# A change to a kernel

A Trainium2 kernel in raw Bass. Each change is traced through the code before it is run; then its result is given, and at the end why.

## The inputs

From the reference program:

~~~python
D_MODEL = 1024
BATCH = 1
SEQ = 256
DEPTH = 1
M_HEADS = 4
M_DQK = 128
M_DV = 128
M_CHUNK = 64
CONV_W = 4
F_HEADS = 8
F_DH = 64
Q_BLOCK = 128
N_EXPERTS = 32
TOP_K = 4
D_FF = D_MODEL
SWIGLU_ALPHA = 1.702
SWIGLU_LIMIT = 7.0
MOE_BLOCK = 256
DN_ALPHA = (2.0 * DEPTH) ** 0.25
DN_BETA = (8.0 * DEPTH) ** -0.25
LN_EPS = 1e-5
M_W = M_HEADS * M_DV
F_W = F_HEADS * F_DH
MQK_W = 2 * M_HEADS * M_DQK
MQK_OFF = 0
MV_OFF = MQK_OFF + MQK_W
MO_OFF = MV_OFF + M_W
MI_OFF = MO_OFF + M_W
MF_OFF = MI_OFF + M_HEADS
FQ_OFF = MF_OFF + M_HEADS
FK_OFF = FQ_OFF + F_W
FV_OFF = FK_OFF + F_W
FF_OFF = FV_OFF + F_W
GM_OFF = FF_OFF + F_HEADS
GF_OFF = GM_OFF + D_MODEL
IN_COLS = GF_OFF + D_MODEL
SPLIT_IDX = (MV_OFF, MO_OFF, MI_OFF, MF_OFF, FQ_OFF, FK_OFF, FV_OFF, FF_OFF, GM_OFF, GF_OFF)
kernel_name = "hybrid_mlstm_fox_moe_deepnorm"
_drawn_inputs = setup_inputs
def setup_inputs(seed: int = 0) -> dict:
    key = jax.random.key(seed)
    ks = jax.random.split(key, 20)
    L, D, E, F = DEPTH, D_MODEL, N_EXPERTS, D_FF
    def nrm(k, shape, scale):
        return jax.random.normal(k, shape, jnp.float32) * scale
    col_scale = np.ones((IN_COLS,), np.float32)
    col_scale[MV_OFF:MV_OFF + M_W] = DN_BETA
    col_scale[FV_OFF:FV_OFF + F_W] = DN_BETA
    b_off = np.zeros((IN_COLS,), np.float32)
    b_off[MF_OFF:MF_OFF + M_HEADS] = np.linspace(3.0, 6.0, M_HEADS)
    b_off[FF_OFF:FF_OFF + F_HEADS] = np.linspace(1.0, 5.0, F_HEADS)
    x = nrm(ks[0], (BATCH, SEQ, D), 1.0)
    w_in = nrm(ks[1], (L, D, IN_COLS), D ** -0.5) * jnp.asarray(col_scale)
    b_in = nrm(ks[2], (L, IN_COLS), 0.02) + jnp.asarray(b_off)
    m_conv_w = nrm(ks[3], (L, CONV_W, MQK_W), CONV_W ** -0.5)
    m_conv_b = nrm(ks[4], (L, MQK_W), 0.02)
    m_norm_g = 1.0 + nrm(ks[5], (L, M_W), 0.02)
    w_bm = nrm(ks[6], (L, M_W, D), DN_BETA * M_W ** -0.5)
    w_bf = nrm(ks[7], (L, F_W, D), DN_BETA * F_W ** -0.5)
    w_o = nrm(ks[8], (L, D, D), DN_BETA * D ** -0.5)
    ln1_g = 1.0 + nrm(ks[9], (L, D), 0.02)
    ln1_b = nrm(ks[10], (L, D), 0.02)
    w_router = nrm(ks[11], (L, D, E), D ** -0.5)
    b_router = nrm(ks[12], (L, E), 0.01)
    w_gu = nrm(ks[13], (L, E, D, 2 * F), DN_BETA * D ** -0.5)
    b_gu = nrm(ks[14], (L, E, 2 * F), 0.02)
    w_dn = nrm(ks[15], (L, E, F, D), DN_BETA * F ** -0.5)
    b_dn = nrm(ks[16], (L, E, D), 0.02)
    ln2_g = 1.0 + nrm(ks[17], (L, D), 0.02)
    ln2_b = nrm(ks[18], (L, D), 0.02)
    return {"x": x, "w_in": w_in, "b_in": b_in, "m_conv_w": m_conv_w, "m_conv_b": m_conv_b,
            "m_norm_g": m_norm_g, "w_bm": w_bm, "w_bf": w_bf, "w_o": w_o,
            "ln1_g": ln1_g, "ln1_b": ln1_b, "w_router": w_router, "b_router": b_router,
            "w_gu": w_gu, "b_gu": b_gu, "w_dn": w_dn, "b_dn": b_dn,
            "ln2_g": ln2_g, "ln2_b": ln2_b}
def setup_inputs(seed=0):
    import zlib
    import numpy as np
    out = dict(_drawn_inputs(seed))
    spreads = {}
    factors = {'m_conv_b': 8.0,
     'm_norm_g': 31.057,
     'b_router': 6.943,
     'b_gu': 8.0,
     'b_dn': 6.31,
     'ln2_g': 23.808,
     'ln2_b': 24.01,
     'w_bf': 3.361}
    for name, (base, spread) in spreads.items():
        noise = np.random.default_rng([zlib.crc32(name.encode()), seed]).standard_normal(out[name].shape)
        drawn = base * np.exp(spread * noise) if base else spread * noise
        out[name] = __import__('jax').numpy.asarray(drawn.astype(out[name].dtype))
    for name, factor in factors.items():
        out[name] = (out[name] * factor).astype(out[name].dtype)
    return out
~~~

## The kernel

This version passes the check below. Parts that the changes do not touch are left out, as marked.

~~~python
from contextlib import ExitStack
import concourse.bass as bass
# ... lines 3 to 8 stand in the diff
ACT = mybir.ActivationFunctionType
AX = mybir.AxisListType
P = 128
D = 1024
T = 256
TT = T // P
KC = D // P
M_HEADS, M_D = 4, 128
F_HEADS, F_D = 8, 64
# ... lines 18 to 27 left out
NEG = -1e30
# ... lines 29 to 42 stand in the diff
    ["N0", "V0"], ["B2", "V1"], ["N1", "V2"], ["B3", "V3"], ["N2"], ["N3"], [], [], [], [], [], [],
]
PARAM_ROWS = dict(mqk=0, mo=8, fq=12, fk=16, gm=20, gf=28, cw=36, cb=68, ng=76)
N_PARAM = 80
def build(nc, x, w_in, b_in, m_conv_w, m_conv_b, m_norm_g, w_bm, w_bf, w_o, ln1_g, ln1_b,
          w_router, b_router, w_gu, b_gu, w_dn, b_dn, ln2_g, ln2_b, out):
    with ExitStack() as ctx:
        def sb(name, shape, dt=F32):
            return ctx.enter_context(nc.sbuf_tensor(name, shape, dt))
# ... lines 52 to 68 stand in the diff
        maskT = sb("maskT", [P, P], BF16)
        maskS = sb("maskS", [P, P], BF16)
        identb = sb("identb", [P, P], BF16)
        ones_b = sb("ones_b", [P, P], BF16)
        below = sb("below", [P, P], BF16)
        upto3 = sb("upto3", [32, 3, 32], BF16)
        start64 = sb("start64", [32, 32], BF16)
# ... lines 76 to 88 stand in the diff
        fkz = fk_words.rearrange("p (b t) -> p b t", t=T)
        ln_g, ln_b = fk_words[:, 0:D], fk_words[:, D:2 * D]
        moe_at = at[0]
# ... lines 92 to 97 stand in the diff
        sel = take(F_HEADS * P).rearrange("p (h m) -> p h m", m=P)
# ... lines 99 to 105 stand in the diff
        wg = p_words[:, 0:KC * 96].rearrange("p (c n) -> p c n", n=96)
        d_words = take(4 * 384)
        dec = d_words[:, 0:768].rearrange("p (b n) -> p b n", n=384)
        ptm = d_words[:, 768:1536].rearrange("p (b n) -> p b n", n=384)
        param_raw = d_words[0:N_PARAM, 0:P]
        tmp_rows = d_words[0:64, 512:512 + 4 * T].rearrange("p (k t) -> p k t", t=T)
        hml_words = take(1024)
        hml = hml_words.rearrange("p (a h d) -> p a h d", a=TT, h=M_HEADS)
        cv = hml_words[:, 0:512].rearrange("p (b t) -> p b t", t=T)
        sg_c = hml_words[:, 512:1024].rearrange("p (b t) -> p b t", t=T)
        ones256 = sg_c[0:64, 0, :]
        rowpack, rowM, rowF = take(T), take(T), take(T)
        upad = take(2 * (T + 4)).rearrange("p (b t) -> p b t", b=2)
        small = take(256)
        negmax = small[:, 0:32]
# ... lines 121 to 124 left out
        hrstd = small[:, 144:152]
# ... lines 126 to 129 left out
        colT = take(TT * 64).rearrange("p (a r) -> p a r", a=TT)
        em = take(8).rearrange("p (a h) -> p a h", a=TT)
        assert at[0] <= ARENA, at[0]
        at[0] = moe_at
# ... lines 134 to 143 left out
        at[0] = route_at
# ... lines 145 to 175 left out
        items_end = sb("items_end", [1, E], I32)
        last_item = sb("last_item", [1, E], I32)
        x_in = sem("x_in"); wg_in = sem("wg_in"); par_in = sem("par_in"); gb_in = sem("gb_in")
# ... lines 179 to 196 stand in the diff
        hf_sb = sem("hf_sb"); dec_sb = sem("dec_sb"); ptm_sb = sem("ptm_sb"); num_sb = sem("num_sb")
        hvar = sem("hvar"); hstd = sem("hstd"); hn_sb = sem("hn_sb"); gates_sig = sem("gates_sig"); hm_sb = sem("hm_sb")
        y_sb = sem("y_sb"); var1 = sem("var1"); std1 = sem("std1"); h1_sb = sem("h1_sb")
        hT_v = sem("hT_v"); hT_a = sem("hT_a"); lgmax = sem("lgmax"); gexp_sb = sem("gexp_sb")
        mask_sb = sem("mask_sb"); nb_sb = sem("nb_sb"); gpg_sb = sem("gpg_sb"); gpgT_sb = sem("gpgT_sb"); own_sb = sem("own_sb")
        tables = sem("tables")
        v_chain = sem("v_chain"); a_chain = sem("a_chain")
        pick_sb = sem("pick_sb"); gated_sb = sem("gated_sb"); selb_sb = sem("selb_sb")
        glu_sb = sem("glu_sb"); sig_sb = sem("sig_sb"); act_sb = sem("act_sb"); moe_v = sem("moe_v")
        xg_sb = sem("xg_sb"); actT_sb = sem("actT_sb"); gatedT_sb = sem("gatedT_sb"); ydn_sb = sem("ydn_sb")
        var2 = sem("var2"); std2 = sem("std2"); fin_sb = sem("fin_sb")
        def chunks(w):
            return w.rearrange("(c p) n -> p c n", p=P)
        def rows(v):
            return v.rearrange("(r p) -> r p", p=P)
        win = w_in[0]
        bin_ = b_in[0]
        block = ctx.enter_context(nc.Block())
        @block.sync
# ... lines 216 to 221 stand in the diff
                sp.dma_start(gbias[dst:dst + n, :], bin_[src:src + n].rearrange("(p a) -> p a", a=1)).then_inc(gb_in, 16)
            for name, src in (("mqk", bin_[MQK:MQK + 1024]), ("mo", bin_[MO:MO + 512]), ("fq", bin_[FQ:FQ + 1024]),
                              ("gm", bin_[GM:GM + 2048]), ("cw", m_conv_w[0].rearrange("j n -> (j n)")),
                              ("cb", m_conv_b[0]), ("ng", m_norm_g[0])):
# ... lines 226 to 243 stand in the diff
            for tt in range(TT):
                sp.dma_start(vm[:, tt, :, 0:M_D], bin_[MV:MV + 512].rearrange("(a h d) -> a h d", a=1, h=M_HEADS)
# ... lines 246 to 265 stand in the diff
                        w_gu[0][bass.ds(e, 1), k * P:(k + 1) * P, :].rearrange("a p n -> p (a n)")
                    sp.dma_start(slot[k], src).then_inc(slot_in[k], 16)
                else:
                    f0 = (k - GU_SLOTS) * 2 * P
# ... lines 270 to 280 stand in the diff
                for k in range(RING):
                    sp.wait_ge(released, last * RING + (k + 1))
                    load_slot(k, e)
            sp.wait_ge(h1_sb, 2 * TT)
            sp.dma_start(ln_g, ln2_g[0:1, :].to_broadcast([P, D])).then_inc(ln2_in, 16)
            sp.dma_start(ln_b, ln2_b[0:1, :].to_broadcast([P, D])).then_inc(ln2_in, 16)
            for tt in range(TT):
                sp.wait_ge(fin_sb, tt + 1)
# ... lines 289 to 293 left out
            def link(ins):
                count[0] += 1
                ins.then_inc(pool_chain, 1)
                pool.wait_ge(pool_chain, count[0])
# ... lines 298 to 353 left out
        def _(pe):
# ... lines 355 to 361 left out
            pe.wait_ge(consts, 1)
            pe.wait_ge(x_in, 16 * TT)
# ... lines 364 to 406 stand in the diff
                    pe.wait_ge(proj_sb, 12)
                    pe.wait_ge(rows_sb, 1)
                    pe.wait_ge(consts, 2)
                    pe.wait_ge(col_sb, 1)
# ... lines 411 to 453 left out
            def numerators(hd):
# ... lines 455 to 462 left out
                pe.matmul(o[:, T:T + M_D + 1], w[:, P:T], vm[:, 0, hd, :], start=True, stop=False)
                pe.matmul(o[:, T:T + M_D + 1], w[:, T:T + P], vm[:, 1, hd, :], start=False, stop=True).then_inc(N_ps, 1)
            kinds = {"S": scores, "T": turn, "V": values, "B": decay, "N": numerators}
# ... lines 466 to 504 stand in the diff
                for g in range(2):
# ... lines 506 to 609 left out
        def _(sc):
            count = [0]
            def link(ins):
# ... lines 613 to 631 stand in the diff
                if b >= 2:
# ... lines 633 to 643 stand in the diff
                sc.wait_ge(max_sb, u + 1)
                if u >= 2:
                    sc.wait_ge(T_ps, u - 1)
                for j in range(len(heads)):
                    last = sc.activation(pr[:, u % 2, j * n:(j + 1) * n], bank[2 + u % 2][:, j * n:(j + 1) * n], ACT.Exp,
                                         bias=negmax[:, 4 * u + j:4 * u + j + 1],
                                         accum_out=rsum[:, 4 * u + j:4 * u + j + 1])
                last.then_inc(exp_sb, 1)
            def decay_exp(hd):
                sc.wait_ge(B_ps, hd + 1)
                if hd >= 2:
                    sc.wait_ge(ptm_sb, hd - 1)
# ... lines 656 to 672 stand in the diff
            for tt in range(TT):
                sc.wait_ge(hT_ps, 2 * tt + 2)
                sc.copy(hT[:, 4:8, tt * P:(tt + 1) * P], bank[5 + 2 * tt][:, :].rearrange("p (c t) -> p c t", t=P)).then_inc(hT_a, 1)
            for tt in range(TT):
                sc.wait_ge(lgmax, tt + 1)
                sc.activation(gexp[:, tt, :], lg[:, tt, :], ACT.Exp, bias=ntop[:, tt:tt + 1]).then_inc(gexp_sb, 1)
# ... lines 679 to 684 left out
            with sc.Fori(0, n) as i:
# ... lines 686 to 691 left out
                sc.wait_ge(released, i * RING + RING)
                sc.copy(ydn, bank[2][:, :]).then_inc(ydn_sb, 1)
            sc.wait_ge(var2, 1)
            sc.activation(lrstd, lrstd, ACT.Sqrt).then_inc(std2, 1)
        @block.vector
        def _(v):
            count = [0]
            def link(ins):
# ... lines 700 to 726 stand in the diff
                    v.wait_ge(qk_sb, b - 1)
                cw = PARAM_ROWS["cw"]
                u, o = upad[:, b % 2, :], cv[:, b % 2, :]
# ... lines 730 to 737 left out
            def silu(b):
                v.wait_ge(csig, b + 1)
                v.scalar_tensor_tensor(out=qk[:, b, :], in0=cv[:, b % 2, :], scalar=1.0 if b < 4 else M_D ** -0.5,
# ... lines 741 to 770 stand in the diff
                v.wait_ge(S_ps, u + 1)
                link(v.tensor_reduce(negmax[:, 4 * u:4 * u + k],
                                     bank[2 + u % 2][:, :].rearrange("p (k n) -> p k n", k=k), AX.X, ALU.max))
                v.tensor_scalar(negmax[:, 4 * u:4 * u + k], negmax[:, 4 * u:4 * u + k], -1.0, None, ALU.mult).then_inc(max_sb, 1)
# ... lines 775 to 818 left out
            dest = [mo[:, b, :] for b in range(4)] + [gm[:, b, :] for b in range(8)] + [gf[:, b, :] for b in range(8)]
            pcol = [8 + b for b in range(4)] + [20 + b for b in range(8)] + [28 + b for b in range(8)]
# ... lines 821 to 830 stand in the diff
                    link(v.reciprocal(hrstd, hrstd))
                    for tt in range(TT):
                        for hd in range(M_HEADS):
                            j = tt * M_HEADS + hd
# ... lines 835 to 853 stand in the diff
# ... lines 854 to 856 left out
            for tt in range(TT):
                for j in range(2):
                    v.wait_ge(mix_ps, 2 * tt + j + 1)
# ... lines 860 to 993 left out
~~~

## The check

Each version is built for the chip and then run in the instruction-level simulator with its race detector on. The run must end, and the outputs must be finite and agree with the reference within bounds. A version can fail by a data race, a semaphore race, a deadlock, NaN or inf, wrong values, a read of memory that it has not written, or a refusal by the build. The simulator fills memory that was never written with NaN and refuses most reads of bytes that still belong to an earlier tile. The race detector takes semaphore waits and drains, with what follows from them, as order. Queue order serves between TensorE's matmuls and transposes, except in the row-tile case below; on another engine it does not order a compute instruction's write after an earlier compute instruction's read, whatever the distance. It also counts as data races, when nothing orders them, two engines on one PSUM bank and 32-partition quadrant, reads included; two matmuls from different row tiles of one tiling mode into one bank and quadrant; and two Pool instructions in which different Q7 cores both read or both write the same 16 partitions, the cores being counted from each operand's start partition. A wait on an engine's compute instruction covers its earlier compute instructions. Most reads of SBUF or PSUM bytes last written under another tensor's name are refused, padding included.

## Change 1, to the kernel above

~~~diff
--- before.py
+++ after.py
@@ -3,6 +3,7 @@
 from concourse import mybir
 F32 = mybir.dt.float32
 BF16 = mybir.dt.bfloat16
+F32R = mybir.dt.float32r
 I32 = mybir.dt.int32
 U32 = mybir.dt.uint32
 ALU = mybir.AluOpType
@@ -29,14 +30,30 @@
 MQK, MV, MO, MI, MF, FQ, FK, FV, FF, GM, GF = 0, 1024, 1536, 2048, 2052, 2056, 2568, 3080, 3592, 3600, 4624
 GROUPS = [MQK, MQK + 512, MV, FQ, FK, FV, MO, GM, GM + 512, GF, GF + 512]
 TOKEN_MAJOR = {2, 5}
-REGION = [0, 1, 2, 3, 4, 5, 0, 1, 2, 3, 0, 4, 5, 1, 2]
 W_BM, W_BF, W_O0, W_O1 = 11, 12, 13, 14
+RAW_REGIONS = 3
 REGIONS = 6
 RWORDS = KC * 512
 ARENA = 21660
 SLOT_WORDS = 2 * D_FF
 RING = 2 * REGIONS
 GU_SLOTS = KC
+SPLITS = 4
+TAIL = ["Y0", "Y1", "Y2", "O0", "Y3", "O1", "Y4", "O2", "Y5", "O3", "Y6", "Y7", "O4", "O5", "O6", "O7"]
+TAIL_AT = 4 * len(GROUPS)
+N_SPLIT = TAIL_AT + len(TAIL)
+BLOCK_UNIT, BLOCK_BANK = [], []
+for _g in range(len(GROUPS)):
+    if _g in TOKEN_MAJOR:
+        BLOCK_UNIT += [4 * _g + 3] * TT
+        BLOCK_BANK += [6, 7]
+    else:
+        BLOCK_UNIT += [4 * _g + q for q in range(4)]
+        BLOCK_BANK += [0, 1, 0, 1]
+def tail_unit(name):
+    return TAIL_AT + TAIL.index(name)
+def last_unit(n):
+    return 4 * n + 3 if n < 11 else tail_unit({W_BM: "Y7", W_BF: "Y7", W_O0: "O3", W_O1: "O7"}[n])
 UNITS = [(1, [2 * u, 2 * u + 1]) for u in range(4)] + [(0, [0, 1, 2, 3]), (0, [4, 5, 6, 7])]
 STEPS = [
     ["S0"], ["S1"], ["T0", "S2"], ["T1", "S3"], ["T2", "S4"], ["T3", "S5"], ["T4", "B0"], ["T5", "B1"],
@@ -52,17 +69,45 @@
         def sem(name):
             return ctx.enter_context(nc.semaphore(name))
         bank = [ctx.enter_context(nc.psum_tensor(f"bank{b}", [P, 512], F32)) for b in range(8)]
+        with ExitStack() as early:
+            early.enter_context(nc.sbuf_tensor("below_split", [P, RAW_REGIONS * RWORDS], F32))
+            split = early.enter_context(nc.sbuf_tensor("split", [P, (REGIONS - RAW_REGIONS) * RWORDS], F32R))
+            heads_split = early.enter_context(nc.sbuf_tensor("heads_split", [P, 5120], F32R))
         ring = sb("ring", [P, REGIONS * RWORDS])
+        arena = sb("arena", [P, ARENA])
+        at = [0]
+        def parts(words, n, t):
+            w = n * t
+            return [words[:, k * w:(k + 1) * w].rearrange("p (b t) -> p b t", t=t) for k in range(2)]
+        x_hi, x_lo = parts(split[:, 0:2 * KC * T], KC, T)
+        y_hi, y_lo = x_hi, x_lo
+        w_split = [split[:, 2 * KC * T + 2 * KC * P * k:2 * KC * T + 2 * KC * P * (k + 1)] for k in range(SPLITS)]
+        hm_hi, hm_lo = parts(heads_split[:, 0:2048], 4, T)
+        hf_hi, hf_lo = parts(heads_split[:, 3072:5120], 4, T)
         def region(n):
-            r = REGION[n]
-            return ring[:, r * RWORDS:(r + 1) * RWORDS]
-        wblk = [region(n).rearrange("p (c n) -> p c n", n=512) for n in range(11)]
-        wbm_sb = region(W_BM).rearrange("p (c n) -> p c n", n=D)
-        wbf_sb = region(W_BF).rearrange("p (c n) -> p c n", n=D)
-        wo_sb = [region(n).rearrange("p (c n) -> p c n", n=512) for n in (W_O0, W_O1)]
+            at_ = (n % RAW_REGIONS) * RWORDS
+            return ring[:, at_:at_ + RWORDS]
+        def raw_pieces(k):
+            if k < TAIL_AT:
+                g, q = k // 4, k % 4
+                w = region(g).rearrange("p (c n) -> p c n", n=512)
+                return g, [w[:, 2 * q:2 * q + 2, :] if g in TOKEN_MAJOR else w[:, :, q * P:(q + 1) * P]]
+            kind, f = TAIL[k - TAIL_AT][0], int(TAIL[k - TAIL_AT][1])
+            if kind == "Y":
+                return W_BF, [region(n).rearrange("p (c n) -> p c n", n=D)[:, :, f * P:(f + 1) * P] for n in (W_BM, W_BF)]
+            n = W_O0 + f // 4
+            return n, [region(n).rearrange("p (c n) -> p c n", n=D)[:, f % 4, :]]
+        def split_pieces(k, part):
+            w = w_split[k % SPLITS][:, part * KC * P:(part + 1) * KC * P]
+            if k < TAIL_AT and k // 4 in TOKEN_MAJOR:
+                return [w.rearrange("p (c n) -> p c n", n=512)]
+            if k < TAIL_AT:
+                return [w.rearrange("p (c n) -> p c n", n=P)]
+            if TAIL[k - TAIL_AT][0] == "Y":
+                return [w[:, b * 512:(b + 1) * 512].rearrange("p (c n) -> p c n", n=P) for b in range(2)]
+            return [w]
         slot = [ring[:, k * SLOT_WORDS:(k + 1) * SLOT_WORDS] for k in range(RING)]
         h = sb("h", [P, TT, D])
-        hT = sb("hT", [P, KC, T])
         bias3 = sb("bias3", [96, 3 * D], BF16)
         ident = sb("ident", [P, P])
         aident = sb("aident", [P, P])
@@ -76,13 +121,10 @@
         param = sb("param", [P, N_PARAM])
         gbias = sb("gbias", [P, 1])
         wr = sb("wr", [P, KC, E])
-        arena = sb("arena", [P, ARENA])
-        at = [0]
         def take(words):
             at[0] += words
             return arena[:, at[0] - words:at[0]]
         qk = take(2048).rearrange("p (b t) -> p b t", t=T)
-        hmT = qk[:, 0:4, :]
         fqT = take(1024).rearrange("p (b t) -> p b t", t=T)
         hfT = fqT
         fk_words = take(2048)
@@ -92,6 +134,8 @@
         gm = take(2048).rearrange("p (b t) -> p b t", t=T)
         gf = take(2048).rearrange("p (b t) -> p b t", t=T)
         mo = take(1024).rearrange("p (b t) -> p b t", t=T)
+        hmT = mo
+        hT = gf
         moe_end, route_at = at[0], at[0]
         vm = take(TT * M_HEADS * (M_D + 1)).rearrange("p (a h d) -> p a h d", a=TT, h=M_HEADS)
         fv = take(TT * 512).rearrange("p (a n) -> p a n", a=TT)
@@ -99,7 +143,6 @@
         route_end = at[0]
         pt_words = take(6 * 512)
         PT = pt_words.rearrange("p (u n) -> p u n", n=512)
-        yT = pt_words[:, 0:2048].rearrange("p (b t) -> p b t", t=T)
         bias_raw = pt_words[0:96, :]
         p_words = take(1024)
         pr = p_words.rearrange("p (b n) -> p b n", n=512)
@@ -179,18 +222,20 @@
         bias_in = sem("bias_in"); vb_in = sem("vb_in"); wr_in = sem("wr_in"); br_in = sem("br_in")
         ln1_in = sem("ln1_in"); ln2_in = sem("ln2_in")
         blk_in = [sem(f"blk_in{n}") for n in range(15)]
+        hi_sb = sem("hi_sb"); lo_sb = sem("lo_sb"); unit_used = sem("unit_used")
         slot_in = [sem(f"slot_in{k}") for k in range(RING)]
         out_done = sem("out_done")
         consts = sem("consts"); pool_chain = sem("pool_chain"); wg_zero = sem("wg_zero")
         bias3_done = sem("bias3_done"); iotas = sem("iotas")
         xT_ps = sem("xT_ps"); par_ps = sem("par_ps"); gate_ps = sem("gate_ps"); col_ps = sem("col_ps")
-        proj_ps = sem("proj_ps"); S_ps = sem("S_ps"); T_ps = sem("T_ps"); V_ps = sem("V_ps")
-        B_ps = sem("B_ps"); N_ps = sem("N_ps"); hm_ps = sem("hm_ps"); y_ps = sem("y_ps"); mix_ps = sem("mix_ps")
+        S_ps = sem("S_ps"); T_ps = sem("T_ps"); V_ps = sem("V_ps")
+        B_ps = sem("B_ps"); N_ps = sem("N_ps"); hm_ps = sem("hm_ps"); mix_ps = sem("mix_ps")
         hT_ps = sem("hT_ps"); lg_ps = sem("lg_ps"); cnt_ps = sem("cnt_ps"); end_ps = sem("end_ps")
         gpgT_ps = sem("gpgT_ps"); item_ps = sem("item_ps")
         released = sem("released")
         scat_ps = sem("scat_ps"); xg_ps = sem("xg_ps"); tr_ps = sem("tr_ps"); dn_ps = sem("dn_ps")
-        xT_v = sem("xT_v"); xT_a = sem("xT_a"); par_sb = sem("par_sb"); u_sb = sem("u_sb"); qk_sb = sem("qk_sb")
+        x_hi_sb = sem("x_hi_sb"); x_lo_sb = sem("x_lo_sb"); xT_a = sem("xT_a"); hf_hi_sb = sem("hf_hi_sb")
+        hf_lo_sb = sem("hf_lo_sb"); hm_hi_sb = sem("hm_hi_sb"); hm_lo_sb = sem("hm_lo_sb"); par_sb = sem("par_sb"); u_sb = sem("u_sb"); qk_sb = sem("qk_sb")
         proj_sb = sem("proj_sb"); logexp = sem("logexp"); z_sb = sem("z_sb"); rows_sb = sem("rows_sb")
         col_sb = sem("col_sb"); em_sb = sem("em_sb"); conv_sb = sem("conv_sb"); csig = sem("csig")
         max_sb = sem("max_sb"); exp_sb = sem("exp_sb"); prob_sb = sem("prob_sb"); PT_sb = sem("PT_sb")
@@ -216,6 +261,14 @@
         def _(sp):
             for tt in range(TT):
                 sp.dma_start(h[:, tt, :], x[0, tt * P:(tt + 1) * P, :]).then_inc(x_in, 16)
+            def load_block(n):
+                if n < 11:
+                    sp.dma_start(region(n).rearrange("p (c n) -> p c n", n=512),
+                                 chunks(win[:, GROUPS[n]:GROUPS[n] + 512])).then_inc(blk_in[n], 16)
+                else:
+                    src = {W_BM: w_bm[0], W_BF: w_bf[0], W_O0: w_o[0][0:512, :], W_O1: w_o[0][512:D, :]}[n]
+                    sp.dma_start(region(n).rearrange("p (c n) -> p c n", n=D), chunks(src)).then_inc(blk_in[n], 16)
+            load_block(0)
             sp.wait_ge(wg_zero, 1)
             for dst, src, n in ((0, MF, 4), (32, FF, 8), (64, MI, 4)):
                 sp.dma_start(wg[:, :, dst:dst + n], chunks(win[:, src:src + n])).then_inc(wg_in, 16)
@@ -226,18 +279,8 @@
                 r = PARAM_ROWS[name]
                 src = rows(src)
                 sp.dma_start(param_raw[r:r + src.shape[0], :], src).then_inc(par_in, 16)
-            def load_block(n):
-                if n < 11:
-                    sp.dma_start(wblk[n], chunks(win[:, GROUPS[n]:GROUPS[n] + 512])).then_inc(blk_in[n], 16)
-                elif n == W_BM:
-                    sp.dma_start(wbm_sb, chunks(w_bm[0])).then_inc(blk_in[n], 16)
-                elif n == W_BF:
-                    sp.dma_start(wbf_sb, chunks(w_bf[0])).then_inc(blk_in[n], 16)
-                else:
-                    j = n - W_O0
-                    sp.dma_start(wo_sb[j], chunks(w_o[0][:, j * 512:(j + 1) * 512])).then_inc(blk_in[n], 16)
-            for n in range(2):
-                load_block(n)
+            load_block(1)
+            load_block(2)
             for g in range(3):
                 sp.dma_start(bias_raw[32 * g:32 * g + 32, 0:2 * D], b_gu[0]).then_inc(bias_in, 16)
                 sp.dma_start(bias_raw[32 * g:32 * g + 32, 2 * D:3 * D], b_dn[0]).then_inc(bias_in, 16)
@@ -246,20 +289,16 @@
                              .to_broadcast([P, M_HEADS, M_D])).then_inc(vb_in, 16)
                 sp.dma_start(fv[:, tt, :], bin_[FV:FV + 512].rearrange("(a n) -> a n", a=1)
                              .to_broadcast([P, 512])).then_inc(vb_in, 16)
-            for n in range(2, 6):
+            sp.dma_start(wr[:, :, :], chunks(w_router[0])).then_inc(wr_in, 16)
+            def load_when_split(n):
+                sp.wait_ge(lo_sb, last_unit(n - RAW_REGIONS) + 1)
                 load_block(n)
-            sp.dma_start(wr[:, :, :], chunks(w_router[0])).then_inc(wr_in, 16)
-            done_after = {0: 4, 1: 8, 2: 10, 3: 14, 4: 18, 5: 20, 6: 24, 7: 28, 8: 32, 9: 36, 10: 40}
-            for n in (6, 7, 8, 9, W_BM, W_BF, 10, W_O0, W_O1):
-                before = max(m for m in range(n) if REGION[m] == REGION[n])
-                sp.wait_ge(proj_ps, done_after[before])
-                load_block(n)
-            sp.wait_ge(S_ps, len(UNITS))
-            sp.dma_start(ln_g, ln1_g[0:1, :].to_broadcast([P, D])).then_inc(ln1_in, 16)
-            sp.dma_start(ln_b, ln1_b[0:1, :].to_broadcast([P, D])).then_inc(ln1_in, 16)
+            for n in range(3, W_O1):
+                load_when_split(n)
             sp.wait_ge(N_ps, M_HEADS)
             sp.wait_ge(V_ps, 4)
             sp.dma_start(br, b_router[0:1, :].to_broadcast([P, E])).then_inc(br_in, 16)
+            load_when_split(W_O1)
             def load_slot(k, e):
                 if k < GU_SLOTS:
                     src = w_gu[0, e, k * P:(k + 1) * P, :] if isinstance(e, int) else \
@@ -270,11 +309,19 @@
                     src = chunks(w_dn[0, e, f0:f0 + 2 * P, :]) if isinstance(e, int) else \
                         w_dn[0][bass.ds(e, 1), f0:f0 + 2 * P, :].rearrange("a (c p) n -> p (a c) n", p=P)
                     sp.dma_start(slot[k].rearrange("p (c n) -> p c n", n=D), src).then_inc(slot_in[k], 16)
-            for slots, signal, value in (((6, 7), proj_ps, 36), ((0, 1), proj_ps, 40), ((8, 9, 10, 11), y_ps, KC),
-                                         ((2, 3, 4, 5), mix_ps, 4)):
-                sp.wait_ge(signal, value)
-                for k in slots:
+            for n in (W_BF, W_O0):
+                sp.wait_ge(lo_sb, last_unit(n) + 1)
+                for k in range(2 * (n % RAW_REGIONS), 2 * (n % RAW_REGIONS) + 2):
                     load_slot(k, 0)
+            sp.wait_ge(unit_used, tail_unit("Y7") + 1)
+            sp.dma_start(ln_g, ln1_g[0:1, :].to_broadcast([P, D])).then_inc(ln1_in, 16)
+            sp.dma_start(ln_b, ln1_b[0:1, :].to_broadcast([P, D])).then_inc(ln1_in, 16)
+            sp.wait_ge(lo_sb, N_SPLIT)
+            for k in (4, 5):
+                load_slot(k, 0)
+            sp.wait_ge(mix_ps, 2 * TT)
+            for k in range(2 * RAW_REGIONS, RING):
+                load_slot(k, 0)
             sp.wait_ge(tables, 1)
             with sp.Fori(1, E) as e:
                 last = sp.value_load(last_item[0:1, bass.ds(e - 1, 1)], min_val=0, max_val=MAX_ITEMS - 1)
@@ -364,43 +411,52 @@
             transposes(h, [4, 5, 6, 7], xT_ps)
             pe.wait_ge(par_in, 16 * 7)
             pe.transpose(bank[3][:, 0:N_PARAM], param_raw, ident[0:N_PARAM, 0:N_PARAM]).then_inc(par_ps, 1)
+            def product(out, stationary, moving, start, stop):
+                (s_hi, s_lo), (m_hi, m_lo) = stationary, moving
+                pe.matmul(out, s_hi, m_hi, start=start, stop=False)
+                pe.matmul(out, s_hi, m_lo, start=False, stop=False)
+                return pe.matmul(out, s_lo, m_hi, start=False, stop=stop)
+            state = {"unit": 0}
+            def project(g, q):
+                k = state["unit"]
+                state["unit"] += 1
+                pe.wait_ge(lo_sb, k + 1)
+                w = [split_pieces(k, part)[0] for part in range(2)]
+                if g in TOKEN_MAJOR:
+                    if q == 0 and g > min(TOKEN_MAJOR):
+                        pe.wait_ge(proj_sb, 2)
+                    for tt in range(TT):
+                        for c in range(2):
+                            f = 2 * q + c
+                            last = product(bank[6 + tt][:, :], [x[:, f, tt * P:(tt + 1) * P] for x in (x_hi, x_lo)],
+                                           [p[:, c, :] for p in w], f == 0, f == KC - 1)
+                else:
+                    n = BLOCK_UNIT.index(k)
+                    before = [m for m in range(n) if BLOCK_BANK[m] == BLOCK_BANK[n]]
+                    if before and before[-1] < 8:
+                        pe.wait_ge(u_sb, before[-1] + 1)
+                    elif before:
+                        pe.wait_ge(proj_sb, before[-1] - 7)
+                    for c in range(KC):
+                        last = product(bank[BLOCK_BANK[n]][:, 0:T], [p[:, c, :] for p in w],
+                                       (x_hi[:, c, :], x_lo[:, c, :]), c == 0, c == KC - 1)
+                last.then_inc(unit_used, 1)
+            pe.wait_ge(x_lo_sb, 4)
+            project(0, 0)
+            project(0, 1)
             pe.wait_ge(wg_in, 48)
-            pe.wait_ge(xT_v, 2)
-            pe.wait_ge(xT_a, 2)
+            pe.wait_ge(xT_a, 4)
             for c in range(KC):
                 last = pe.matmul(bank[2][0:96, 0:T], wg[:, c, :], hT[:, c, :], start=(c == 0), stop=(c == KC - 1))
             last.then_inc(gate_ps, 1)
-            state = {"block": 0}
-            def free_bank(n):
-                m = n - 2
-                if 0 <= m < 8:
-                    pe.wait_ge(u_sb, m + 1)
-                elif m >= 8:
-                    pe.wait_ge(proj_sb, m - 7)
-            def project(g, b):
-                n = state["block"]
-                if b == 0:
-                    pe.wait_ge(blk_in[g], 16)
-                free_bank(n)
-                for c in range(KC):
-                    if g in TOKEN_MAJOR:
-                        last = pe.matmul(bank[n % 2][:, :], hT[:, c, b * P:(b + 1) * P], wblk[g][:, c, :],
-                                         start=(c == 0), stop=(c == KC - 1))
-                    else:
-                        last = pe.matmul(bank[n % 2][:, 0:T], wblk[g][:, c, b * P:(b + 1) * P], hT[:, c, :],
-                                         start=(c == 0), stop=(c == KC - 1))
-                last.then_inc(proj_ps, 1)
-                state["block"] += 1
-            for b in range(4):
-                project(0, b)
-            pe.wait_ge(rows_sb, 1)
-            pe.wait_ge(par_sb, 1)
-            for tt in range(TT):
-                last = pe.transpose(bank[3][:, tt * P:(tt + 1) * P], rowpack[:, tt * P:(tt + 1) * P], ident[:, :])
-            last.then_inc(col_ps, 1)
-            for g in range(1, 6):
-                for b in range(2 if g in TOKEN_MAJOR else 4):
-                    project(g, b)
+            for k in range(2, 24):
+                project(k // 4, k % 4)
+                if k == 8:
+                    pe.wait_ge(rows_sb, 1)
+                    pe.wait_ge(par_sb, 1)
+                    for tt in range(TT):
+                        last = pe.transpose(bank[3][:, tt * P:(tt + 1) * P], rowpack[:, tt * P:(tt + 1) * P], ident[:, :])
+                    last.then_inc(col_ps, 1)
             def scores(u):
                 tt, heads = UNITS[u]
                 if u == 0:
@@ -466,39 +522,53 @@
             for k, steps in enumerate(STEPS):
                 for s in steps:
                     kinds[s[0]](int(s[1]))
+                if k == 18:
+                    pe.wait_ge(hn_sb, 1)
+                    for b in range(2):
+                        for j in range(2):
+                            for tt in range(TT):
+                                last = pe.transpose(bank[2 + b][:, (j * TT + tt) * P:(j * TT + tt + 1) * P],
+                                                    hml[:, tt, 2 * b + j, :], ident[:, :])
+                        last.then_inc(hm_ps, 1)
                 project(6 + k // 4, k % 4)
-            pe.wait_ge(hn_sb, 1)
-            for b in range(2):
-                for j in range(2):
-                    for tt in range(TT):
-                        last = pe.transpose(bank[2 + b][:, (j * TT + tt) * P:(j * TT + tt + 1) * P],
-                                            hml[:, tt, 2 * b + j, :], ident[:, :])
-                last.then_inc(hm_ps, 1)
-            for f in range(KC):
+            def branches(f):
+                k = tail_unit(f"Y{f}")
                 if f == 0:
-                    pe.wait_ge(hm_sb, 4)
-                    pe.wait_ge(hf_sb, 4)
+                    pe.wait_ge(hm_lo_sb, 2)
+                    pe.wait_ge(hf_lo_sb, 1)
                     pe.wait_ge(num_sb, 4)
-                    pe.wait_ge(blk_in[W_BM], 16)
-                    pe.wait_ge(blk_in[W_BF], 16)
                 if f >= 2:
                     pe.wait_ge(y_sb, f - 1)
-                for c in range(4):
-                    pe.matmul(bank[4 + f % 2][:, 0:T], wbm_sb[:, c, f * P:(f + 1) * P], hmT[:, c, :],
-                              start=(c == 0), stop=(c == 3))
-                for c in range(4):
-                    last = pe.matmul(bank[6 + f % 2][:, 0:T], wbf_sb[:, c, f * P:(f + 1) * P], hfT[:, c, :],
-                                     start=(c == 0), stop=(c == 3))
-                last.then_inc(y_ps, 1)
+                pe.wait_ge(lo_sb, k + 1)
+                for b, (hi, lo) in enumerate(((hm_hi, hm_lo), (hf_hi, hf_lo))):
+                    w = [split_pieces(k, part)[b] for part in range(2)]
+                    for c in range(4):
+                        last = product(bank[4 + 2 * b + f % 2][:, 0:T], [p[:, c, :] for p in w], (hi[:, c, :], lo[:, c, :]),
+                                       c == 0, c == 3)
+                last.then_inc(unit_used, 1)
+            def mix(c, tt, j):
+                w = [split_pieces(tail_unit(f"O{c}"), part)[0][:, j * 512:(j + 1) * 512] for part in range(2)]
+                return product(bank[2 * tt + j][:, :], [y[:, c, tt * P:(tt + 1) * P] for y in (y_hi, y_lo)], w,
+                               c == 0, c == KC - 1)
+            def mix_both(c):
+                if c == 0:
+                    pe.wait_ge(proj_sb, 32)
+                    pe.wait_ge(hm_sb, 2)
+                pe.wait_ge(lo_sb, tail_unit(f"O{c}") + 1)
+                pe.wait_ge(y_sb, c + 1)
+                for tt in range(TT):
+                    for j in range(2):
+                        last = mix(c, tt, j)
+                last.then_inc(unit_used, 1)
+            for name in TAIL[:-SPLITS]:
+                (branches if name[0] == "Y" else mix_both)(int(name[1]))
             for tt in range(TT):
                 for j in range(2):
-                    if tt == 0:
-                        pe.wait_ge(blk_in[W_O0 + j], 16)
-                    for c in range(KC):
+                    for c in range(KC - SPLITS, KC):
                         if tt == 0 and j == 0:
+                            pe.wait_ge(lo_sb, tail_unit(f"O{c}") + 1)
                             pe.wait_ge(y_sb, c + 1)
-                        last = pe.matmul(bank[2 * tt + j][:, :], yT[:, c, tt * P:(tt + 1) * P], wo_sb[j][:, c, :],
-                                         start=(c == 0), stop=(c == KC - 1))
+                        last = mix(c, tt, j)
                     last.then_inc(mix_ps, 1)
             pe.wait_ge(wr_in, 16)
             for tt in range(TT):
@@ -613,19 +683,33 @@
                 count[0] += 1
                 ins.then_inc(a_chain, 1)
                 sc.wait_ge(a_chain, count[0])
-            for g in (2, 3):
+            def split_high(k):
+                n, pieces = raw_pieces(k)
+                if k in (0, TAIL_AT) or raw_pieces(k - 1)[0] != n:
+                    sc.wait_ge(blk_in[n], 16)
+                    if n == W_BF:
+                        sc.wait_ge(blk_in[W_BM], 16)
+                if k >= SPLITS:
+                    sc.wait_ge(unit_used, k - SPLITS + 1)
+                for src, dst in zip(pieces, split_pieces(k, 0)):
+                    last = sc.copy(dst, src)
+                last.then_inc(hi_sb, 1)
+            for g in range(4):
                 sc.wait_ge(xT_ps, g + 1)
+                sc.copy(x_hi[:, 2 * g:2 * g + 2, :], bank[4 + g][:, :].rearrange("p (c t) -> p c t", t=T)).then_inc(x_hi_sb, 1)
+            for k in range(2):
+                split_high(k)
+            for g in range(4):
                 sc.copy(hT[:, 2 * g:2 * g + 2, :], bank[4 + g][:, :].rearrange("p (c t) -> p c t", t=T)).then_inc(xT_a, 1)
-            sc.wait_ge(z_sb, 1)
-            link(sc.activation(tmp_rows[:, 2, :], tmp_rows[:, 1, :], ACT.Exp))
-            sc.activation(tmp_rows[:, 1, :], tmp_rows[:, 2, :], ACT.Ln, bias=1.0).then_inc(logexp, 1)
+            for k in range(2, SPLITS):
+                split_high(k)
             def conv_sigmoid(b):
                 sc.wait_ge(conv_sb, b + 1)
                 if b >= 2:
                     sc.wait_ge(qk_sb, b - 1)
                 sc.activation(sg_c[:, b % 2, :], cv[:, b % 2, :], ACT.Sigmoid).then_inc(csig, 1)
             for b in range(8):
-                sc.wait_ge(proj_ps, b + 1)
+                sc.wait_ge(unit_used, b + 1)
                 if b == 0:
                     sc.wait_ge(par_sb, 1)
                     sc.wait_ge(consts, 2)
@@ -633,11 +717,19 @@
                     sc.wait_ge(conv_sb, b - 1)
                 sc.activation(upad[:, b % 2, 3:3 + T], bank[b % 2][:, 0:T], ACT.Identity,
                               bias=param[:, b:b + 1]).then_inc(u_sb, 1)
+                split_high(b + SPLITS)
                 if b >= 1:
                     conv_sigmoid(b - 1)
+                if b == 2:
+                    sc.wait_ge(z_sb, 1)
+                    link(sc.activation(tmp_rows[:, 2, :], tmp_rows[:, 1, :], ACT.Exp))
+                    sc.activation(tmp_rows[:, 1, :], tmp_rows[:, 2, :], ACT.Ln, bias=1.0).then_inc(logexp, 1)
             conv_sigmoid(7)
-            sc.wait_ge(col_sb, 1)
-            sc.activation(em, colT[:, :, 32:36], ACT.Exp).then_inc(em_sb, 1)
+            for k in range(8, 24):
+                split_high(k + SPLITS)
+                if k == 12:
+                    sc.wait_ge(col_sb, 1)
+                    sc.activation(em, colT[:, :, 32:36], ACT.Exp).then_inc(em_sb, 1)
             def softmax_exp(u):
                 tt, heads = UNITS[u]
                 n = (tt + 1) * P
@@ -656,17 +748,36 @@
                 for s, (o, n) in enumerate(((0, T), (T, P))):
                     sc.activation(dec[:, hd % 2, o:o + n], bank[2][:, o:o + n], ACT.Exp,
                                   bias=colT[:, s, hd:hd + 1]).then_inc(dec_sb, 1)
-            for steps in STEPS:
+            def open_gate(g, blocks):
+                sc.wait_ge(proj_sb, blocks)
+                sc.activation(g, g, ACT.Sigmoid).then_inc(gates_sig, 1)
+            for k, steps in enumerate(STEPS):
                 for s in steps:
                     if s[0] == "S":
                         softmax_exp(int(s[1]))
                     if s[0] == "B":
                         decay_exp(int(s[1]))
-            sc.wait_ge(hvar, 1)
-            sc.activation(hrstd, hrstd, ACT.Sqrt).then_inc(hstd, 1)
-            for g, blocks in ((mo, 16), (gm, 24), (gf[:, 0:4, :], 28), (gf[:, 4:8, :], 32)):
-                sc.wait_ge(proj_sb, blocks)
-                sc.activation(g, g, ACT.Sigmoid).then_inc(gates_sig, 1)
+                split_high(24 + k + SPLITS)
+                if k == 12:
+                    open_gate(mo, 16)
+                if k == 13:
+                    open_gate(gm[:, 0:4, :], 24)
+                if k == 14:
+                    sc.wait_ge(hf_sb, 4)
+                    sc.copy(hf_hi, hfT).then_inc(hf_hi_sb, 1)
+                if k == 15:
+                    sc.wait_ge(hvar, 1)
+                    sc.activation(hrstd, hrstd, ACT.Sqrt).then_inc(hstd, 1)
+                if k == 16:
+                    open_gate(gm[:, 4:8, :], 24)
+                if k == 17:
+                    open_gate(gf[:, 0:4, :], 28)
+            for b in range(2):
+                sc.wait_ge(hm_sb, b + 1)
+                sc.copy(hm_hi[:, 2 * b:2 * b + 2, :], hmT[:, 2 * b:2 * b + 2, :]).then_inc(hm_hi_sb, 1)
+            open_gate(gf[:, 4:8, :], 32)
+            for k in range(TAIL_AT + SPLITS, N_SPLIT):
+                split_high(k)
             for tt in range(TT):
                 sc.wait_ge(var1, tt + 1)
                 sc.activation(lrstd[:, tt:tt + 1], lrstd[:, tt:tt + 1], ACT.Sqrt).then_inc(std1, 1)
@@ -700,27 +811,37 @@
                 count[0] += 1
                 ins.then_inc(v_chain, 1)
                 v.wait_ge(v_chain, count[0])
-            for g in (0, 1):
-                v.wait_ge(xT_ps, g + 1)
-                v.tensor_copy(hT[:, 2 * g:2 * g + 2, :], bank[4 + g][:, :].rearrange("p (c t) -> p c t", t=T)).then_inc(xT_v, 1)
+            def split_low(k):
+                v.wait_ge(hi_sb, k + 1)
+                for src, hi, lo in zip(raw_pieces(k)[1], split_pieces(k, 0), split_pieces(k, 1)):
+                    last = v.tensor_tensor(lo, src, hi.bitcast(F32), ALU.subtract)
+                last.then_inc(lo_sb, 1)
+            for g in range(4):
+                v.wait_ge(x_hi_sb, g + 1)
+                v.tensor_tensor(x_lo[:, 2 * g:2 * g + 2, :], bank[4 + g][:, :].rearrange("p (c t) -> p c t", t=T),
+                                x_hi[:, 2 * g:2 * g + 2, :].bitcast(F32), ALU.subtract).then_inc(x_lo_sb, 1)
             v.wait_ge(par_ps, 1)
             v.tensor_copy(param[:, :], bank[3][:, 0:N_PARAM]).then_inc(par_sb, 1)
-            v.wait_ge(gate_ps, 1)
-            v.wait_ge(gb_in, 48)
+            for k in range(SPLITS):
+                split_low(k)
             z, ln1p, logf, gate_in = (tmp_rows[:, k, :] for k in range(4))
-            link(v.tensor_scalar(z, bank[2][0:64, 0:T], gbias[0:64, :], None, ALU.add))
-            v.scalar_tensor_tensor(out=ln1p, in0=z, scalar=-1.0, in1=z, op0=ALU.mult, op1=ALU.min).then_inc(z_sb, 1)
-            v.tensor_scalar(gate_in[0:4, :], bank[2][64:68, 0:T], gbias[64:68, :], None, ALU.add)
-            v.wait_ge(logexp, 1)
-            link(v.scalar_tensor_tensor(out=logf, in0=z, scalar=0.0, in1=ln1p, op0=ALU.min, op1=ALU.subtract))
-            v.wait_ge(consts, 2)
-            link(v.tensor_tensor_scan(z, ones256, logf, 0.0, ALU.mult, ALU.add))
-            link(v.tensor_tensor(rowpack[0:4, :], gate_in[0:4, :], z[0:4, :], ALU.subtract))
-            link(v.tensor_tensor_scan(ln1p[0:4, :], rowpack[0:4, :], rowpack[0:4, :], 0.0, ALU.max, ALU.max))
-            v.tensor_scalar(rowM[0:4, :], ln1p[0:4, :], -1.0, None, ALU.mult)
-            v.scalar_tensor_tensor(out=rowpack[32:36, :], in0=z[0:4, :], scalar=-1.0, in1=ln1p[0:4, :],
-                                   op0=ALU.mult, op1=ALU.subtract)
-            v.tensor_scalar(rowF[0:8, :], z[32:40, :], -1.0, None, ALU.mult).then_inc(rows_sb, 1)
+            def gate_inputs():
+                v.wait_ge(gate_ps, 1)
+                v.wait_ge(gb_in, 48)
+                link(v.tensor_scalar(z, bank[2][0:64, 0:T], gbias[0:64, :], None, ALU.add))
+                v.scalar_tensor_tensor(out=ln1p, in0=z, scalar=-1.0, in1=z, op0=ALU.mult, op1=ALU.min).then_inc(z_sb, 1)
+                v.tensor_scalar(gate_in[0:4, :], bank[2][64:68, 0:T], gbias[64:68, :], None, ALU.add)
+            def gate_rows():
+                v.wait_ge(logexp, 1)
+                link(v.scalar_tensor_tensor(out=logf, in0=z, scalar=0.0, in1=ln1p, op0=ALU.min, op1=ALU.subtract))
+                v.wait_ge(consts, 2)
+                link(v.tensor_tensor_scan(z, ones256, logf, 0.0, ALU.mult, ALU.add))
+                link(v.tensor_tensor(rowpack[0:4, :], gate_in[0:4, :], z[0:4, :], ALU.subtract))
+                link(v.tensor_tensor_scan(ln1p[0:4, :], rowpack[0:4, :], rowpack[0:4, :], 0.0, ALU.max, ALU.max))
+                v.tensor_scalar(rowM[0:4, :], ln1p[0:4, :], -1.0, None, ALU.mult)
+                v.scalar_tensor_tensor(out=rowpack[32:36, :], in0=z[0:4, :], scalar=-1.0, in1=ln1p[0:4, :],
+                                       op0=ALU.mult, op1=ALU.subtract)
+                v.tensor_scalar(rowF[0:8, :], z[32:40, :], -1.0, None, ALU.mult).then_inc(rows_sb, 1)
             def conv(b):
                 v.wait_ge(u_sb, b + 1)
                 if b >= 2:
@@ -741,30 +862,37 @@
                                        in1=sg_c[:, b % 2, :], op0=ALU.mult, op1=ALU.mult).then_inc(qk_sb, 1)
             for b in range(8):
                 conv(b)
-                if b == 4:
-                    v.wait_ge(col_ps, 1)
-                    v.tensor_copy(colT, bank[3][:, 0:TT * P].rearrange("p (a r) -> p a r", a=TT)[:, :, 0:64]).then_inc(col_sb, 1)
+                split_low(b + SPLITS)
+                if b == 1:
+                    gate_inputs()
+                if b == 3:
+                    gate_rows()
                 if b >= 1:
                     silu(b - 1)
             silu(7)
-            v.wait_ge(vb_in, 64)
-            for tt in range(TT):
-                v.wait_ge(proj_ps, 9 + tt)
-                v.tensor_tensor(vm[:, tt, :, 0:M_D], bank[tt % 2][:, :].rearrange("p (h d) -> p h d", h=M_HEADS),
-                                vm[:, tt, :, 0:M_D], ALU.add).then_inc(proj_sb, 1)
-            for b in range(4):
-                v.wait_ge(proj_ps, 11 + b)
-                v.tensor_scalar(fqT[:, b, :], bank[b % 2][:, 0:T], param[:, 12 + b:13 + b], F_D ** -0.5,
-                                ALU.add, ALU.mult).then_inc(proj_sb, 1)
-            for b in range(4):
-                v.wait_ge(proj_ps, 15 + b)
-                for j in range(2):
-                    r = slice(64 * j, 64 * j + 64)
-                    last = v.tensor_scalar(fkz[r, 2 * b + j, :], bank[b % 2][r, 0:T], param[r, 16 + b:17 + b], None, ALU.add)
-                last.then_inc(proj_sb, 1)
-            for tt in range(TT):
-                v.wait_ge(proj_ps, 19 + tt)
-                v.tensor_tensor(fv[:, tt, :], bank[tt % 2][:, :], fv[:, tt, :], ALU.add).then_inc(proj_sb, 1)
+            for k in range(8, 24):
+                v.wait_ge(unit_used, k + 1)
+                split_low(k + SPLITS)
+                if k == 9:
+                    v.wait_ge(col_ps, 1)
+                    v.tensor_copy(colT, bank[3][:, 0:TT * P].rearrange("p (a r) -> p a r", a=TT)[:, :, 0:64]).then_inc(col_sb, 1)
+                b = k % 4
+                if k == 11:
+                    v.wait_ge(vb_in, 64)
+                    for tt in range(TT):
+                        v.tensor_tensor(vm[:, tt, :, 0:M_D], bank[6 + tt][:, :].rearrange("p (h d) -> p h d", h=M_HEADS),
+                                        vm[:, tt, :, 0:M_D], ALU.add).then_inc(proj_sb, 1)
+                elif 12 <= k < 16:
+                    v.tensor_scalar(fqT[:, b, :], bank[b % 2][:, 0:T], param[:, 12 + b:13 + b], F_D ** -0.5,
+                                    ALU.add, ALU.mult).then_inc(proj_sb, 1)
+                elif 16 <= k < 20:
+                    for j in range(2):
+                        r = slice(64 * j, 64 * j + 64)
+                        last = v.tensor_scalar(fkz[r, 2 * b + j, :], bank[b % 2][r, 0:T], param[r, 16 + b:17 + b], None, ALU.add)
+                    last.then_inc(proj_sb, 1)
+                elif k == 23:
+                    for tt in range(TT):
+                        v.tensor_tensor(fv[:, tt, :], bank[6 + tt][:, :], fv[:, tt, :], ALU.add).then_inc(proj_sb, 1)
             def row_max(u):
                 tt, heads = UNITS[u]
                 k = len(heads)
@@ -821,10 +949,10 @@
             for k, steps in enumerate(STEPS):
                 for s in after.get(k, []) + [s for s in steps if s[0] != "B"]:
                     kinds[s[0]](int(s[1]))
-                v.wait_ge(proj_ps, 21 + k)
+                v.wait_ge(unit_used, 24 + k + 1)
                 v.tensor_scalar(dest[k], bank[k % 2][:, 0:T], param[:, pcol[k]:pcol[k] + 1], None, ALU.add).then_inc(proj_sb, 1)
+                split_low(24 + k + SPLITS)
                 if k == 13:
-                    v.wait_ge(proj_sb, 26)
                     v.tensor_scalar(hrstd, hstat.rearrange("p (k s) -> p k s", s=2)[:, :, 1], LN_EPS, None, ALU.add).then_inc(hvar, 1)
                 if k == 15:
                     v.wait_ge(hstd, 1)
@@ -835,19 +963,36 @@
                             last = v.tensor_scalar(hml[:, tt, hd, :], hml[:, tt, hd, :], hstat[:, 2 * j:2 * j + 1],
                                                    hrstd[:, j:j + 1], ALU.subtract, ALU.mult)
                     last.then_inc(hn_sb, 1)
-            v.wait_ge(gates_sig, 1)
-            for hd in range(M_HEADS):
-                v.wait_ge(hm_ps, hd // 2 + 1)
-                ng = PARAM_ROWS["ng"] + hd
-                v.scalar_tensor_tensor(out=hmT[:, hd, :], in0=bank[2 + hd // 2][:, (hd % 2) * T:(hd % 2 + 1) * T],
-                                       scalar=param[:, ng:ng + 1], in1=mo[:, hd, :], op0=ALU.mult, op1=ALU.mult).then_inc(hm_sb, 1)
-            yt = upad.rearrange("p b t -> p (b t)")[:, 0:2 * T].rearrange("p (b t) -> p b t", t=T)
-            for f in range(KC):
-                v.wait_ge(y_ps, f + 1)
-                v.wait_ge(gates_sig, 3 + f // 4)
-                v.tensor_tensor(yT[:, f, :], bank[4 + f % 2][:, 0:T], gm[:, f, :], ALU.mult)
-                link(v.tensor_tensor(yt[:, f % 2, :], bank[6 + f % 2][:, 0:T], gf[:, f, :], ALU.mult))
-                v.tensor_tensor(yT[:, f, :], yT[:, f, :], yt[:, f % 2, :], ALU.add).then_inc(y_sb, 1)
+                if k == 16:
+                    v.wait_ge(hf_hi_sb, 1)
+                    v.tensor_tensor(hf_lo, hfT, hf_hi.bitcast(F32), ALU.subtract).then_inc(hf_lo_sb, 1)
+                if k == 18:
+                    v.wait_ge(gates_sig, 1)
+                    for b in range(2):
+                        v.wait_ge(hm_ps, b + 1)
+                        for hd in (2 * b, 2 * b + 1):
+                            ng = PARAM_ROWS["ng"] + hd
+                            last = v.scalar_tensor_tensor(out=hmT[:, hd, :], in0=bank[2 + b][:, (hd % 2) * T:(hd % 2 + 1) * T],
+                                                          scalar=param[:, ng:ng + 1], in1=mo[:, hd, :],
+                                                          op0=ALU.mult, op1=ALU.mult)
+                        last.then_inc(hm_sb, 1)
+            def merge(f):
+                v.wait_ge(unit_used, tail_unit(f"Y{f}") + 1)
+                v.wait_ge(gates_sig, (2, 3, 4, 5)[2 * (f // 4) + 1] if f >= 4 else 4)
+                v.tensor_tensor(gm[:, f, :], bank[4 + f % 2][:, 0:T], gm[:, f, :], ALU.mult)
+                link(v.tensor_tensor(gf[:, f, :], bank[6 + f % 2][:, 0:T], gf[:, f, :], ALU.mult))
+                link(v.tensor_tensor(gm[:, f, :], gm[:, f, :], gf[:, f, :], ALU.add))
+                link(v.tensor_copy(y_hi[:, f, :], gm[:, f, :]))
+                v.tensor_tensor(y_lo[:, f, :], gm[:, f, :], y_hi[:, f, :].bitcast(F32), ALU.subtract).then_inc(y_sb, 1)
+            for b in range(2):
+                v.wait_ge(hm_hi_sb, b + 1)
+                v.tensor_tensor(hm_lo[:, 2 * b:2 * b + 2, :], hmT[:, 2 * b:2 * b + 2, :],
+                                hm_hi[:, 2 * b:2 * b + 2, :].bitcast(F32), ALU.subtract).then_inc(hm_lo_sb, 1)
+            for t, name in enumerate(TAIL):
+                if name[0] == "Y":
+                    merge(int(name[1]))
+                if t + SPLITS < len(TAIL):
+                    split_low(TAIL_AT + t + SPLITS)
             def statistics(src, tt):
                 for j in range(2):
                     last = v.bn_stats(bn6[:, 12 * tt + 6 * j:12 * tt + 6 * j + 6], src(j))
~~~

### Trace

1. Hunks in order.
 - F32R is added. REGION and its six raw weight regions give way to three (`n % RAW_REGIONS`), with units, `TAIL`, `BLOCK_UNIT` and `BLOCK_BANK`.
 - Allocation: `split` and `heads_split` (F32R) are opened and closed before `ring` and `arena`. `hT` moves to `gf`, `hmT` to `mo`, `yT` goes.
 - Semaphores: `hi_sb`, `lo_sb`, `unit_used` and the x/hf/hm hi/lo ones are added; `proj_ps`, `y_ps` and `xT_v` go.
 - SP: loads are gated by `lo_sb`; slots and `ln_g`/`ln_b` get new waits.
 - PE: three-matmul `product`, units on banks 0/1 and 6/7, a new tail.
 - ACT: `split_high`; the log/exp of the gates moves into the conv loop at b == 2; gate sigmoids move into the steps.
 - Vector: `split_low`; gate work is cut into `gate_inputs` (b == 1) and `gate_rows` (b == 3); `wait_ge(proj_sb, 26)` is removed; `merge` is new.

2. Overlay. `below_split` is 3·4096 = 12288 words and `split` another 12288, together the 24576 words of `ring`. So `split` lies on slots 6..11. Inside it, x parts take 4096 words and four unit slots of 2048 take 8192, exactly 12288. `heads_split` lies on arena words 0:5120: `hm_*` on 0:2048 (`qk`), `hf_*` on 3072:5120 (`fk_words`). Raw loads touch only regions 0..2 of `ring`. Slots 6..11 load after `mix_ps` 4, and are then read under `ring`. `ln_g`/`ln_b` are rewritten as `arena` after `unit_used` 56. The names are consistent in the printed lines.

3. Unit ring. `split_high(k)` waits `unit_used, k - SPLITS + 1`; unit 4 waits 1, unit 27 waits 24, unit 59 waits 56 (Y7). PE signals `unit_used` after waiting `lo_sb`, so the Vector reads of the old slot are covered too. `split_low(k)` waits `hi_sb, k + 1`, which also carries ACT's wait on `blk_in`. Counts: 4 + 8 + 16 + 20 + 12 = 60 = N_SPLIT on both engines. No slot race.

4. Raw regions. n = 3 waits `lo_sb` 4, n = 12 waits 40, n = 13 waits 44, n = 14 waits `tail_unit("Y7") + 1` = 56. Could W_O1 deadlock? Its first consumer is O4, unit 56. `split_low(55)` comes at t = 7 and needs `unit_used` 52, which is O2; O2 needs `y_sb` 3 from Y2. The load then starts before O4's split at t = 8. Closed.

5. Banks. Unit 12 is block 10, earlier bank-0 block 6, wait `u_sb` 7. Unit 14 is block 12, earlier block 10, wait `proj_sb` 3 = two `vm` adds plus the first `fqT`. Unit 24 is block 20, earlier block 16, wait `proj_sb` 9. Token-major units 8..11 use banks 6/7 after `xT_a` 4 and `x_lo_sb` 4; units 20..23 wait `proj_sb` 2. The interleaved groups lie in different banks, so one's clearing of the written bits leaves the other alone. Closed.

6. Tail waits. gates_sig order is mo 1, gm low 2, gm high 3, gf low 4, gf high 5; `merge` waits 4 for f < 4 and 5 after. The `y_hi` write lands on `x_hi` only after `unit_used` 45, past every projection. The links inside `merge` cover its chained reads.

7. `hT = gf`. ACT writes it, PE reads it for the gates, and Vector writes `gf` at steps 12..19 after `gate_ps`. Closed. Whether the MoE tensors sharing that range are written before the router reads `hT` depends on lines left out.

8. The removed `wait_ge(proj_sb, 26)`. `hstat` is written by Vector in omitted lines and read at k == 13. The `proj_sb` 24 branch of the remaining `hi_sb` 42 wait, through unit 37, reaches only step 11's Vector projection write. If the last statistic is issued at step 13 without a link, this read has no wait. The omitted lines decide; it stays a suspicion.

9. Moved gate work. The old Vector code ran the scan before any `conv`, hence before any `conv_sigmoid`. The scan is `v.tensor_tensor_scan(z, ones256, logf, 0.0, ALU.mult, ALU.add)`. Where is `ones256`? The unchanged line reads `ones256 = sg_c[0:64, 0, :]`, and `sg_c = hml_words[:, 512:1024]`. So the constant shares bytes with the sigmoid buffer of even blocks.

10. Who writes those bytes before the scan now?
 - ACT b = 1: `conv_sigmoid(0)` waits `conv_sb` 1 and writes `sg_c[:, 0, :]`, all 128 partitions and 256 columns.
 - Vector b = 1: `silu(0)` waits `csig` 1.
 - Vector b = 3: `gate_rows()` runs after `conv(3)` and `split_low(7)`; only then does the scan read `ones256`.
 The ones are therefore gone already: `csig` 1 precedes the scan on Vector. `wait_ge(consts, 2)` does not restore them, for it only attests an earlier fill. The running sum would be multiplied by sigmoid values, corrupting both gate families.

11. Is there also an unordered pair? At ACT b = 3 the order is: the `upad` activation (`u_sb` 4), `split_high(7)`, then `conv_sigmoid(2)`, writing `sg_c[:, 2 % 2, :]`, block 0 again. Its waits are `conv_sb` 3 and `qk_sb` 1. Both come from Vector trips b = 2 and b = 1, ahead of the scan.
 Vector b = 3 waits `u_sb` 4, `hi_sb` 8, `logexp` 1 and `consts` 2, then scans. `hi_sb` 8 is ACT's `split_high(7)`, issued before `conv_sigmoid(2)`; `logexp` is from ACT b = 2. `csig` 3 is waited only in `silu(2)`, after `gate_rows`.
 So no wait orders the Vector read of `sg_c[0:64, 0, :]` against the ACT write to it, in either direction.

12. Could another path order them? ACT's b = 3 `unit_used` 4 comes from PE unit 3, which waits `lo_sb` 4 and `u_sb` 2, both before the scan. PE's `rows_sb` wait is after unit 8. `z_sb` and `logexp` both end before the scan is issued. Nothing closes it. The Trainium skill's overview says the engines run in parallel and synchronize only through semaphores, and that unsynced concurrent access to one memory is a real hazard.

13. Neighbours. `tmp_rows` lies in `d_words` apart from `cv` and `sg_c`; ACT reads `tmp_rows[:, 1]` after `z_sb`, and `rowpack` is ready before PE's `rows_sb` wait. No second fault appears there.

14. Weighing. The certain finding is `ones256` aliased with `sg_c` block 0: a read by the Vector scan and a write by ACT `conv_sigmoid(2)` with no order on any schedule. The overwritten ones (step 10) would also give wrong outputs, but those show only at the final comparison, after the detector has met the pair early in the run. Step 8 comes later and is only possible. The forecast is a data race on SBUF, with wrong values as the alternative report.

Verdict before the run: it fails with a data race (chance of passing: 4 in 100).

### Result

The version failed with a data race.

~~~text
PsumBankConflict: PSUM bank conflict (core 0): Activation READ(bank4) and the earlier DVE READ(bank4) both use PSUM bank 4, partitions 0-31, and nothing orders them: the earlier instruction is DVE instruction #1 and engine Activation is only synchronized with DVE instructions through #0.
Prior Instruction I-2451 : DVE TensorTensor wait:S[x_hi_sb]>=1 out=[dt.float32r@split_set+2048:[[12288, 128], [1, 512]]] in=[dt.float32@bank4_set:[[512, 128], [1, 512]], dt.float32@split_set:[[12288, 128], [1, 512]]] op=AluOpType.subtract  update:S[x_lo_sb]++1
Current Instruction I-2138 : ACT TensorCopy out=[dt.float32@arena_set+7168:[[21660, 128], [1, 512]]] in=[dt.float32@bank4_set:[[512, 128], [1, 512]]]  update:S[xT_a]++1
~~~

## Trying a fix

The message pairs two reads of bank 4. The prior is Vector's `x_lo` subtract (waits `x_hi_sb` 1, bumps `x_lo_sb`); the current is Activation's copy into `hT` (bumps `xT_a`, arena word 7168 = `gf`). ACT copies `x_hi` for g = 0..3, splits units 0 and 1, then rereads banks 4..7 for `hT` without waiting for Vector. The change's second ACT loop set this off. Each copy must wait for `x_lo_sb` g + 1; waiting there keeps the `x_hi` copies free. All four banks have the slip. Unordered sharing also stands in steps 9 to 11: `ones256` lies in `sg_c` block 0, so it needs its own storage. Step 8's removed wait likely covered the last `hstat` write, on left-out lines; `proj_sb` 26 is restored.

~~~diff
--- before.py
+++ after.py
@@ -157,5 +157,5 @@
         cv = hml_words[:, 0:512].rearrange("p (b t) -> p b t", t=T)
         sg_c = hml_words[:, 512:1024].rearrange("p (b t) -> p b t", t=T)
-        ones256 = sg_c[0:64, 0, :]
+        ones256 = sb("ones256", [64, T])[:, :]
         rowpack, rowM, rowF = take(T), take(T), take(T)
         upad = take(2 * (T + 4)).rearrange("p (b t) -> p b t", b=2)
@@ -701,4 +701,5 @@
                 split_high(k)
             for g in range(4):
+                sc.wait_ge(x_lo_sb, g + 1)
                 sc.copy(hT[:, 2 * g:2 * g + 2, :], bank[4 + g][:, :].rearrange("p (c t) -> p c t", t=T)).then_inc(xT_a, 1)
             for k in range(2, SPLITS):
@@ -954,4 +955,5 @@
                 split_low(24 + k + SPLITS)
                 if k == 13:
+                    v.wait_ge(proj_sb, 26)
                     v.tensor_scalar(hrstd, hstat.rearrange("p (k s) -> p k s", s=2)[:, :, 1], LN_EPS, None, ALU.add).then_inc(hvar, 1)
                 if k == 15:
~~~

`x_lo_sb` depends only on `x_hi_sb`, so the new ACT wait orders each bank without a cycle. `proj_sb` stands at 2 + 4 + 4 + 2 + 14 = 26 when step 13 has written, so that wait ends. `ones256` adds 256 words per partition, while the change removed a separate `hT` of 2048, so space should hold. The risks are the left-out Pool fill and `after` table, and faults further on in the tail that the early stop hid. Chance of passing: 66 in 100.

The patched version passed the check.

The run confirms that the patched version passes the check; it was not run on a chip. The patch cures the bank fault. It gives up ACT's freedom to copy `hT` from a bank before Vector's subtract there has ended, and takes 256 more words. No run tested the `ones256` and `proj_sb` 26 hunks alone; the latter, like the trust in Pool's fill, rests on left-out lines.

## Why change 1 failed

The deciding rule stands in the check: two engines on one PSUM bank and 32-partition quadrant race when nothing orders them, reads included. Before the change ACT copied g = 2, 3 (banks 6, 7) and Vector g = 0, 1 (banks 4, 5), so none of these four banks had two readers of the transposed `x`.

The Trainium skill's PSUM page reports ScalarE-read with VectorE-read on one bank and quadrant raising `PSUM_COLLISION`, mostly with wrong data, so on a chip the copies could return wrong data if the two reads overlap; that overlap was not run.

The trace in hindsight. The forecast of a data race was right, but its place was wrong: steps 9 to 12 chose an SBUF pair, while the message names bank 4. Step 5 checked only projection banks, and no step compared the `hT` copy with the `x_lo` subtract. Step 14's "data race on SBUF" was not what the detector reported: the bank pair comes earlier in the run. The `ones256` fault of steps 9 to 12 holds on the printed code, though it was not run alone; the patched version gives `ones256` a tensor of its own and lacks it. Step 8 rested on left-out lines; the patched version restores `v.wait_ge(proj_sb, 26)`, and the result leaves that doubt open.

To carry over. When a change makes a second engine read a PSUM bank and 32-partition quadrant that another engine also reads, look for waits or drains that order the two reads, directly or through other engines, since two reads can also collide there.
